# A change to a kernel

A Trainium2 kernel in raw Bass. Each change is traced through the code before it is run; then its result is given, and at the end why.

## The inputs

From the reference program:

~~~python
D_MODEL = 1024
BATCH = 1
SEQ = 512
DEPTH = 2
PLE_DIM = 256
ROPE_THETA = 500000.0
MAX_POS_OFFSET = 4096
A_HEAD_DIM = 64
A_HEADS = D_MODEL // (2 * A_HEAD_DIM)
A_ROT = A_HEAD_DIM // 4
A_PATTERNS = ((128, 1), (512, 4), (2048, 16))
B_HEADS = D_MODEL // 128
B_Q_LORA = 3 * D_MODEL // 8
B_KV_LORA = D_MODEL // 4
B_NOPE = 64
B_ROPE = 32
B_V = 64
C_HEAD_DIM = 64
C_HEADS = D_MODEL // (2 * C_HEAD_DIM)
C_ROT = C_HEAD_DIM // 4
D_FF = 256 * math.ceil(8 * D_MODEL / 3 / 256)
CONV_WIDTH = 3
Q_BLOCK = 128
LN_EPS = 1e-5
RMS_EPS = 1e-6
NEG_INF = -1e30
N_AB = (DEPTH + 1) // 2
N_C = DEPTH // 2
ALPHA = (2 * DEPTH) ** 0.25
BETA = (8 * DEPTH) ** -0.25
A_WIDTH = A_HEADS * A_HEAD_DIM
AB_IN = 3 * A_WIDTH + B_Q_LORA + B_KV_LORA + B_ROPE
AB_MIX = A_WIDTH + B_HEADS * B_V
C_QK = C_HEADS * 2 * C_HEAD_DIM
C_MIX = C_HEADS * 2 * C_HEAD_DIM
N_BRANCH = 4
BRANCH_WIDTH = D_MODEL // N_BRANCH
HEAD_DIM = 64
NSA_HEADS = BRANCH_WIDTH // HEAD_DIM
NSA_CMP_LEN = 32
def setup_inputs(seed=0):
    out = dict(first_inputs(seed))
    for name, value in second_inputs(seed + 1).items():
        if name != "x":
            out[name + "_2"] = value
    return out
def setup_inputs(seed=0):
    import zlib
    import numpy as np
    out = dict(_drawn_inputs(seed))
    spreads = {}
    factors = {'ab_q_norm': 8.0,
     'ab_kv_norm': 8.0,
     'c_subln': 8.0,
     'ffn_conv_b': 7.645,
     'cmp_pos_2': 5.358,
     'cmp_b1_2': 21.996,
     'cmp_b2_2': 8.0}
    for name, (base, spread) in spreads.items():
        noise = np.random.default_rng([zlib.crc32(name.encode()), seed]).standard_normal(out[name].shape)
        drawn = base * np.exp(spread * noise) if base else spread * noise
        out[name] = __import__('jax').numpy.asarray(drawn.astype(out[name].dtype))
    for name, factor in factors.items():
        out[name] = (out[name] * factor).astype(out[name].dtype)
    return out
~~~

## The kernel

This version passes the check below. Parts that the changes do not touch are left out, as marked.

~~~python
import math
from contextlib import ExitStack
import numpy as np
import concourse.bass as bass
from concourse import mybir
F32 = mybir.dt.float32
F32R = mybir.dt.float32r
BF16 = mybir.dt.bfloat16
I32 = mybir.dt.int32
ALU = mybir.AluOpType
ACT = mybir.ActivationFunctionType
AX_X = mybir.AxisListType.X
P = 128
S = 512
# ... lines 15 to 19 left out
A_HEADS = 8
B_HEADS, B_NOPE, B_ROPE, B_QK = 8, 64, 32, 96
# ... lines 22 to 52 left out
    for layer in range(DEPTH):
# ... lines 54 to 61 left out
    for layer in range(DEPTH):
# ... lines 63 to 71 left out
BLOCKS = block_plan()
AT = {key: n for n, key in enumerate(BLOCKS)}
# ... lines 74 to 106 left out
        kind, at = key[0], key[1:]
# ... lines 108 to 279 left out
    for layer in range(DEPTH):
# ... lines 281 to 293 left out
    for layer in range(DEPTH):
        jobs += [(kind, layer) for kind in ("kskw", "nq0", "nq1", "kc")]
    return jobs
ROPES = rope_jobs()
ROPE_AT = {key: n for n, key in enumerate(ROPES)}
# ... lines 299 to 321 left out
def build(nc, dram, out):
    ctx = ExitStack()
    with ctx:
# ... lines 325 to 334 left out
        region = sb("region", [P, REGION * KB])
# ... lines 336 to 349 left out
        unit = sb("unit", [P, 1])
# ... lines 351 to 374 left out
        def parts(name, kb, *shape, base=region_at):
# ... lines 376 to 391 left out
        moving = parts("moving", 0, KD, S)
# ... lines 393 to 402 left out
        kpe = place(132, S)
        lat_square = z[:, 1:6, :]
        lat = mix[:, 3:8, :]
# ... lines 406 to 408 left out
        k_b = place(92, 8, S)
# ... lines 410 to 469 left out
        hi_ready, parts_ready = sem("hi_ready"), sem("parts_ready")
# ... lines 471 to 474 left out
        half_done, block_done = sem("half_done"), sem("block_done")
# ... lines 476 to 481 left out
        kc_raw, roped = sem("kc_raw"), sem("roped")
        rope_swapped, rope_freed, rope_sined = sem("rope_swapped"), sem("rope_freed"), sem("rope_sined")
        lat_raw, qb_stored, kb_stored = sem("lat_raw"), sem("qb_stored"), sem("kb_stored")
        squared, summed, std_ready, normed = sem("squared"), sem("summed"), sem("std_ready"), sem("normed")
# ... lines 486 to 488 left out
        turned, pt_stored, weighed, attended = sem("turned"), sem("pt_stored"), sem("weighed"), sem("attended")
# ... lines 490 to 501 left out
        kpe_spread = sem("kpe_spread")
# ... lines 503 to 506 left out
        stored, prepared, spread = sem("stored"), sem("prepared"), sem("spread")
# ... lines 508 to 513 left out
        T = {}
# ... lines 515 to 546 left out
        for layer in range(DEPTH):
# ... lines 548 to 552 left out
        for layer in range(DEPTH):
# ... lines 554 to 559 left out
        for layer in range(DEPTH):
# ... lines 561 to 591 left out
        def done(key):
            return AT[key] + 1
# ... lines 594 to 629 left out
        def _(pe):
# ... lines 631 to 660 left out
            def project_pair(first, two_banks, ready, behind=None):
# ... lines 662 to 664 left out
                for k in range(KD):
# ... lines 666 to 668 left out
                    pe.wait_ge(parts_ready, T["parts"][ready + (k,)])
# ... lines 670 to 688 left out
            def first_products(tokens, w, banks, ready):
                pe.wait_ge(first_upper, 1)
                pe.wait_ge(hi_ready, T["parts"][ready + (0,)])
                for a, b in ((0, 0), (0, 1), (1, 0)):
                    if b:
                        half_of(0, 0)
                    if a:
                        pe.wait_ge(parts_ready, T["parts"][ready + (0,)])
# ... lines 697 to 700 left out
            def tokens_values(keys, lhs, banks, width, per, ready=None):
                for i, key in enumerate(keys):
                    w = both(w_parts, np.s_[:, AT[key] % RING, :])
                    for j in range(per):
# ... lines 705 to 712 left out
                        if ready:
                            pe.wait_ge(parts_ready, T["parts"][ready + (i * per + j,)])
# ... lines 715 to 719 left out
            def scores(u, i, q, k, extra, causal=False, in_parts=None):
                t = TURN_AT[(u, i)]
                if t >= 2:
                    pe.wait_ge(maxed if u[0] == "A" else exped, 2 * t - 2)
# ... lines 724 to 739 left out
            def heads_in_pairs(units, q, k, v, extra, causal=False, seed=None, between=None, last_rope=None,
# ... lines 741 to 766 left out
                for u, i in turns[:AHEAD]:
# ... lines 768 to 770 left out
                    if last_rope and i == 0:
                        pe.wait_ge(rope_freed, ROPE_AT[last_rope] + 1)
                if opened:
                    opened()
                if last_rope:
                    pe.wait_ge(roped, ROPE_AT[last_rope] + 1)
# ... lines 777 to 803 left out
            def spread_heads(g):
# ... lines 805 to 807 left out
                for n in range(4 * g, 4 * g + 4):
                    rows = slice(32 * (n % 4), 32 * (n % 4) + 32)
                    if g:
                        pe.wait_ge(normed, T["normed"][("C", n - 4)])
                    pe.matmul(spread_bank(n), ident[rows, rows.start:rows.start + 1].broadcast_to([32, P]), rstd[rows, g, :],
                              start=True, stop=True).then_inc(c_spread, 1)
            def heads_blended(units, q, k, v, rhs, in_parts):
# ... lines 815 to 824 left out
                def values(u, t):
                    g = GROUP_AT[u]
                    if t == 0:
                        pe.wait_ge(pt_stored, TURN_AT[(u, ST - 1)] + 1)
                        pe.wait_ge(attended, g)
                        if u[1] == 0:
                            pe.wait_ge(rope_freed, ROPE_AT[("qkC", C_ORDER[4])] + 1)
# ... lines 832 to 836 left out
                def later_half(n):
                    t, h = later[n]
                    if h == 0:
                        before = later[n - 1][0] if n else C_ORDER[3]
                        pe.wait_ge(rope_freed, ROPE_AT[("qkC", before)] + 1)
                    project_half(("qkC", t), psum[7][:], rhs, h)
                def score(u, i):
                    if i == 0:
                        pe.wait_ge(roped, ROPE_AT[("qkC", 8 + u[1])] + 1)
# ... lines 846 to 849 left out
                pe.wait_ge(rope_freed, ROPE_AT[("qkC", C_ORDER[1])] + 1)
                project(("qkC", C_ORDER[3]), psum[7][:], rhs)
                score(*turns[2])
                pe.wait_ge(rope_freed, ROPE_AT[("qkC", C_ORDER[2])] + 1)
# ... lines 854 to 856 left out
                for n, (u, i) in enumerate(turns):
# ... lines 858 to 867 left out
                    if n == C_SINGLE + 1:
                        pe.wait_ge(roped, ROPE_AT[("qkC", C_ORDER[-1])] + 1)
# ... lines 870 to 973 left out
            def project_first_p(layer):
                pe.wait_ge(parts_ready, T["parts"][("p", layer)])
# ... lines 976 to 1008 left out
            def mixer_a():
# ... lines 1010 to 1015 left out
                for n in range(5):
                    if n < 4:
                        pe.wait_ge(v_stored, T["v"][("A", n)])
# ... lines 1019 to 1030 left out
                for t in range(7):
                    if t >= 4:
                        pe.wait_ge(rope_freed, ROPE_AT[("qkA", t - 4)] + 1)
                    elif t == 1:
                        pe.wait_ge(rope_freed, ROPE_AT[("kpe",)] + 1)
# ... lines 1036 to 1038 left out
                    if t == 0:
                        sum_squares(None, psum[6], 3, lambda n: lat_square[:, n, :], lambda n: ("lat", n))
                        sum_squares(None, psum[7], 2, lambda n: lat_square[:, 3 + n, :], lambda n: ("lat", 3 + n))
            def mixer_b():
                pe.wait_ge(parts_ready, T["parts"][("lat", 4)])
                for i in range(3):
                    w = arrived(("qup", i))
                    for c in range(2):
                        n = 2 * i + c
                        if n >= 4:
                            pe.wait_ge(attended, GROUP_AT[("A", n - 2)] + 1)
                        for k in range(3):
                            if 3 * c + k == 4:
                                mm.then_inc(half_done, 1)
                                arrived(("qup", i), 1)
# ... lines 1054 to 1056 left out
                for j in range(4):
# ... lines 1058 to 1060 left out
                    if j < 2:
                        pe.wait_ge(rope_freed, ROPE_AT[("qB", j)] + 1)
# ... lines 1063 to 1068 left out
                pe.wait_ge(roped, ROPE_AT[("qB", 1)] + 1)
# ... lines 1070 to 1073 left out
                for k in range(2):
                    w = arrived(("kvv", 0), k)
                    mm = passes(psum[4 + st][:], cols_of(moved(3 + k), st * P, P), cols_of(w, k * S, S), k == 0, k == 1)
                    if (st, k) == (3, 0):
                        mm.then_inc(half_done, 1)
                return mm
            def heads_ab(kind):
                if kind == "A":
                    pe.wait_ge(v_stored, T["v"][("A", 3)])
                    pe.wait_ge(roped, ROPE_AT[("qkA", 5)] + 1)
# ... lines 1084 to 1090 stand in the diff
                def k(u, c):
                    return qk_a[half(c), 4 + u[1], :] if u[0] == "A" else k_b[0:B_QK, 2 * u[1] + c, :]
                def v(u, t, c):
                    lo = HD * (2 * u[1] + c)
                    return v_ab[:, t, lo:lo + HD]
                def opened():
                    if kind == "A":
                        project_half(("qkA", 7), psum[7][:], moved, 0)
                    else:
                        values_b(3).then_inc(block_done, 1)
                        pe.wait_ge(v_stored, T["v"][("B", 1)])
                def before_second():
                    values_b(2)
                    pe.wait_ge(kb_stored, B_HEADS)
# ... lines 1105 to 1107 left out
                def last_keys(n):
                    if n == 0:
                        project_half(("qkA", 7), psum[7][:], moved, 1)
                    elif n == 5:
                        pe.wait_ge(roped, ROPE_AT[("qkA", 7)] + 1)
                heads_in_pairs([u for u in UNITS if u[0] == kind], q, k, v, lambda u: [],
                               last_rope=("qkA", 6) if kind == "A" else None, opened=opened,
                               second=before_second if kind == "B" else None,
                               between=last_keys if kind == "A" else values_stored)
            def mixer_c():
# ... lines 1118 to 1122 left out
                for n, bank in enumerate((6, 7, 6)):
                    if n < 2:
                        pe.wait_ge(v_stored, T["v"][("C", n + 2)])
                    else:
                        pe.wait_ge(rope_freed, ROPE_AT[("qkC", C_ORDER[n - 2])] + 1)
# ... lines 1128 to 1142 left out
            def compress(layer, i):
                if i == 0:
                    pe.wait_ge(parts_ready, T["parts"][("blocks", layer)])
# ... lines 1146 to 1163 left out
            def tokens_first(layer):
# ... lines 1165 to 1167 left out
                mm.then_inc(spread, 1)
# ... lines 1169 to 1171 left out
                mm.then_inc(spread, 1)
            def compressed_scores(layer):
                pe.wait_ge(roped, ROPE_AT[("kc", layer)] + 1)
# ... lines 1175 to 1191 left out
            def project_second(layer):
# ... lines 1193 to 1209 left out
                pe.wait_ge(rope_freed, ROPE_AT[("kskw", layer)] + 1)
# ... lines 1211 to 1213 left out
                pe.wait_ge(rope_freed, ROPE_AT[("nq0", layer)] + 1)
                project(("fq", layer, 1), psum[0][:], rhs)
                compress(layer, 1)
                pe.wait_ge(rope_freed, ROPE_AT[("nq1", layer)] + 1)
# ... lines 1218 to 1239 left out
                def pool_products():
                    prepared_at("pooled")
                    for g in range(4):
                        rows = slice(HD * (g % 2), HD * (g % 2) + HD)
                        at = lo + 192 + HD * (g // 2)
                        pe.matmul(psum[4 + g][rows, :], small_w[rows, at:at + HD], mix[rows, 2 + g // 2, :], start=True,
                                  stop=True).then_inc(spread, 1)
# ... lines 1247 to 1284 left out
            def merge(layer):
                n0 = AT[("merge", layer, 0, 0)]
                per = N_BRANCH + 1
                with pe.Fori(0, KD // 4) as it:
                    for d in range(4):
# ... lines 1290 to 1303 left out
                        pe.wait_ge(parts_ready, T["parts"][("branch", layer, GATE_ORDER[-1])])
# ... lines 1305 to 1370 left out
        def _(act):
# ... lines 1372 to 1376 left out
            def upper(key, dst, src):
                act.activation(dst, src, ACT.Copy).then_inc(hi_ready, 1)
            def values(keys, blk, dst, src):
                act.wait_ge(block_done, done(blk))
# ... lines 1381 to 1487 left out
            def mixer_a():
                act.wait_ge(constants_bf, 3)
                for n in range(5):
                    act.wait_ge(block_done, done(("lat", n)))
                    act.activation(lat[:, n, :], psum[n % 4][:], ACT.Copy).then_inc(lat_raw, 1)
                    act.wait_ge(lat_raw, n + 1)
                    act.activation(lat_square[:, n, :], lat[:, n, :], ACT.Square).then_inc(squared, 1)
                deviation(("lat", 0), psum[6], Q_LORA, col("eps_rms"), 0)
                deviation(("lat", 1), psum[7], KV_LORA, col("eps_rms"), 1)
            def mixer_b():
                for h in range(B_HEADS):
                    act.wait_ge(block_done, done(("qup", 1 + h // 4)))
                    bank = psum[2 + h // 2 if h < 4 else 4 + h // 2]
                    act.activation(q_b[0:B_NOPE, h, :], bank[HD * (h % 2):HD * (h % 2) + HD, :], ACT.Copy,
                                   scale=B_QK ** -0.5).then_inc(qb_stored, 1)
                act.wait_ge(block_done, done(("kvk", 0)))
# ... lines 1504 to 1506 left out
            def split_mix(layer, tiles):
                for n in tiles:
                    act.wait_ge(normed, T["normed"][("C", n)])
                    upper(("mix", layer, n), moving[0][:, n, :], mix_c[:, n, :] if n < 4 else spread_bank(n))
            def scaled_ahead(i):
                tiles = z_ffn if i % 2 else z
                act.wait_ge(block_done, done(("down", i // 2, 0, 0) if i % 2 else ("mixout", i // 2, 0)))
# ... lines 1514 to 1517 left out
            def keep_first_p(layer, n):
                if n < 3:
                    act.wait_ge(p_projected, 3 * layer + n + 1)
                else:
                    act.wait_ge(block_done, done(("pleproj", layer, 0)))
                act.activation(first_p[n], psum[FIRST_P_BANK[n]][:], ACT.Copy).then_inc(p_kept, 1)
            def norm_squares(i):
                src = z_ffn if i % 2 else z
                if i % 2 == 0:
                    act.wait_ge(p_loaded, 16 * (i // 2 + 1))
                    act.wait_ge(parts_ready, T["parts"][("mix", i // 2, KD - 1)])
# ... lines 1529 to 1555 left out
                for n in range(KD):
                    if i % 2 == 0 and 1 < n < 5:
                        keep_first_p(i // 2, n - 1)
                    act.wait_ge(normed, T["normed"][("ln", i, n)])
                    act.activation(moving[0][:, n, :], scaled_bank(i, n), ACT.Identity,
                                   bias=col(name, KD * (i // 2) + n)).then_inc(hi_ready, 1)
# ... lines 1562 to 1576 left out
            def per_layer(layer):
                for n in range(KD):
                    act.wait_ge(block_done, done(("plegate", layer, n)))
# ... lines 1580 to 1595 left out
            def heads_ab(kind):
                if kind == "A":
                    act.activation(table_in[:, 0:1], col("eps_ln"), ACT.Exp)
                def values_between(n):
# ... lines 1600 to 1603 left out
                    else:
                        act.wait_ge(block_done, done(("kvv", 0)))
# ... lines 1606 to 1609 left out
            def mixer_c():
                for half in range(2):
                    act.wait_ge(block_done, done(("vC", 4 * half + 3)))
# ... lines 1613 to 1623 left out
            def gain(i, n):
# ... lines 1625 to 1628 left out
                if i < DEPTH:
                    act.activation(gained[0][:, n, :], x[:, n, :], ACT.Copy,
                                   scale=col("norm2_g", KD * i + n)).then_inc(hi_ready, 1)
                act.activation(z[:, n, :], x[:, n, :], ACT.Square).then_inc(squared, 1)
            def rms(i):
# ... lines 1634 to 1636 left out
                for n in range(KD if i < DEPTH else 0):
                    act.wait_ge(normed, T["normed"][("rms", i, n)])
# ... lines 1639 to 1651 left out
            def project_second(layer):
                at = lambda key: act.wait_ge(block_done, done(key))
                def upper_second(key, src, scale=1.0):
                    if key[0] == "n":
                        act.wait_ge(roped, ROPE_AT[(key, layer)] + 1)
# ... lines 1657 to 1664 left out
                ins.then_inc(hi_ready, 1)
                act.wait_ge(roped, ROPE_AT[("kskw", layer)] + 1)
# ... lines 1667 to 1672 left out
                act.wait_ge(spread, 6 * layer + 1)
                store(gate_col, psum[6].rearrange("p (i n) -> p i n", i=ST)[:, :, 8:20])
                act.wait_ge(spread, 6 * layer + 2)
# ... lines 1676 to 1713 left out
                for g in range(4):
                    act.wait_ge(spread, 6 * layer + g + 3)
# ... lines 1716 to 1725 left out
            def heads_second(layer):
                def gate_raw(n):
                    if n and n % 3 == 0:
                        t = n // 3 - 1
                        act.wait_ge(block_done, done(("sgate", layer, t)))
# ... lines 1731 to 1760 left out
        def _(dve):
# ... lines 1762 to 1779 left out
            def rope_second(job, tile, sin, scale=1.0, outs=None, late_bank=None):
                rows = tile.shape[0]
                bank = (psum[4 + ROPE_AT[job] % 2] if late_bank is None else late_bank)[0:rows, :]
# ... lines 1783 to 1785 left out
                ins.then_inc(roped, 1)
            def lower(key, pair, src):
                dve.wait_ge(hi_ready, T["parts"][key])
                dve.tensor_tensor(pair[1], src, pair[0].bitcast(F32), ALU.subtract).then_inc(parts_ready, 1)
            def inverse(dst, src, rows):
# ... lines 1791 to 1793 left out
                link(dve.transpose(dst, few.unsqueeze(2).broadcast_to([rows.stop - rows.start, S // 32, 32])))
            def normalize(key, tiles, gains, buf, behind=None, first=None, bank=None):
# ... lines 1796 to 1800 left out
                for n, (dst, src) in enumerate(tiles):
                    if bank is not None and n >= 3:
                        dve.wait_ge(parts_ready, T["parts"][("h2", key[1], n - 3)])
                    dve.scalar_tensor_tensor(out=dst, in0=src, scalar=gains(n), in1=by, op0=ALU.mult,
                                             op1=ALU.mult).then_inc(normed, 1)
# ... lines 1806 to 1809 left out
            def attention(units, evacuate, causal=False, masked=False, gate=None, first=()):
                turns = [(u, i) for u in units for i in range(ST)]
                def normalised(u, i):
                    t = TURN_AT[(u, i)]
                    at = 2 * (t % 4)
                    w = (i + 1) * P if causal else S
                    dve.wait_ge(exped, 2 * t + 2)
                    link(dve.reciprocal(rownorm[:, at:at + 2], rowsum[:, at:at + 2]))
                    for c in range(2):
                        p, by = prob_slot(u, t, c)[:, 0:w], rownorm[:, at + c:at + c + 1]
                        g = gate(u, c, i) if gate else None
                        dve.tensor_scalar(p, p, by, g, ALU.mult, ALU.bypass if g is None else ALU.mult).then_inc(scaled, 1)
                def finish(u):
                    g = GROUP_AT[u]
                    dve.wait_ge(weighed, g + 1)
                    dve.tensor_copy(evacuate(u), out_bank(u)).then_inc(attended, 1)
                pending = [step if type(step) is tuple else (0, step) for step in first]
                for n, (u, i) in enumerate(turns):
                    t = TURN_AT[(u, i)]
                    w = (i + 1) * P if causal else S
                    b, at = 2 * (t % 2), 2 * (t % 4)
                    dve.wait_ge(scored, t + 1)
                    if masked:
                        if t >= 3:
                            dve.wait_ge(turned, t - 2)
                        for c in range(2):
                            dve.tensor_tensor_reduce(
                                out=prob_slot(u, t, c), in0=psum[b + c], in1=log_count[:, i, :], scale=-1.0, scalar=3.0e38,
                                op0=ALU.add, op1=ALU.min, accum_out=negmax[:, at + c:at + c + 1]).then_inc(maxed, 1)
# ... lines 1839 to 1852 left out
            def setup():
                dve.nop().then_inc(hid_ready, 2)
                dve.nop().then_inc(merged, 2)
                for n in range(KD):
                    lower(("x", 0, n), both(moving, np.s_[:, n, :]), x[:, n, :])
# ... lines 1858 to 1892 left out
            def mixer_a():
                dve.wait_ge(block_done, done(("kpe", 0)))
                rope_first(("kpe",), psum[1][0:B_QK, :], kpe[0:B_QK, :], cos_b[0:B_QK, :], SWAP_B)
                rope_second(("kpe",), kpe[0:B_QK, :], sin_b[0:B_QK, :])
                steps = latent_norms()
                for t in range(7):
                    scale = HD ** -0.5 if t < 4 else 1.0
                    dve.wait_ge(block_done, done(("qkA", t)))
                    rope_first(("qkA", t), psum[t % 4][:], qk_a[:, t, :], cos_a, SWAP_A, scale)
                    if t < 6:
                        rope_second(("qkA", t), qk_a[:, t, :], sin_a, scale)
                        steps[t]()
            def mixer_b():
                dve.wait_ge(block_done, done(("qup", 0)))
                for r in range(2):
                    rope_first(("qB", r), psum[r][:], q_rope[:, r, :], cos_b, SWAP_B, B_QK ** -0.5)
                for r in range(2):
                    outs = [(q_b[B_NOPE:B_QK, 4 * r + c, :], slice(B_ROPE * c, B_ROPE * c + B_ROPE)) for c in range(4)]
                    rope_second(("qB", r), q_rope[:, r, :], sin_b, B_QK ** -0.5, outs)
            def latent_norms():
                steps = []
                for j, (name, lo, hi) in enumerate((("q_norm", 0, 3), ("kv_norm", 3, 5))):
                    def invert(j=j):
                        dve.wait_ge(std_ready, T["std"][("lat", j)])
                        inverse(rstd[:, j, :], std[:, j, :], slice(0, P))
                    steps.append(invert)
                    for n in range(lo, hi):
                        def scale(n=n, j=j, gain=col(name, n - lo)):
                            dve.scalar_tensor_tensor(out=lat[:, n, :], in0=lat[:, n, :], scalar=gain,
                                                     in1=rstd[:, j, :], op0=ALU.mult, op1=ALU.mult).then_inc(normed, 1)
                        steps.append(scale)
                return steps
            def split_here(key, n, src):
                dve.tensor_copy(moving[0][:, n, :], src).then_inc(hi_ready, 1)
                lower(key, both(moving, np.s_[:, n, :]), src)
            def mixed_steps():
                def split(n):
                    dve.wait_ge(block_done, done(("qup", 2) if n < 3 else ("kvv", 0)))
                    dve.wait_ge(attended, GROUP_AT[("A" if n < 4 else "B", n % 4)] + 1)
                    split_here(("mix", 0, n), n, mix[:, n, :])
                return [(2 if n < 4 else ST * (n - 3) + 4, lambda n=n: split(n)) for n in range(KD)]
            def latent_steps():
                def last_keys():
                    dve.wait_ge(block_done, done(("qkA", 7)))
                    rope_first(("qkA", 7), psum[7][:], qk_a[:, 7, :], cos_a, SWAP_A)
# ... lines 1938 to 1956 stand in the diff
                    dve.wait_ge(later_in, 16 * N_LATER)
                attention([u for u in UNITS if u[0] == kind], lambda u: mix[:, (0 if u[0] == "A" else 4) + u[1], :],
                          masked=kind == "A", first=latent_steps() if kind == "A" else mixed_steps())
            def add_early(tiles, n, early, summed_all):
                ins = dve.tensor_tensor(early_sum, tiles[:, 0, :] if n == 1 else early_sum, tiles[:, n, :], ALU.add)
                if n == early - 1:
                    ins.then_inc(summed_all, 1)
                else:
                    link(ins)
            def shift(i, n):
                tiles = z_ffn if i % 2 else z
# ... lines 1968 to 1975 left out
            def residual(i):
                layer = i // 2
                tiles = z_ffn if i % 2 else z
                def bank_of(n):
                    if i % 2 == 0:
                        dve.wait_ge(block_done, done(("mixout", layer, n)))
                        return psum[n % 4][:]
                    if n < 4:
                        dve.wait_ge(block_done, done(("down", layer, 0, KF // 2 - 1)))
# ... lines 1985 to 1987 left out
                    else:
                        dve.wait_ge(block_done, done(("down", layer, 1, KF // 2 - 1)))
# ... lines 1990 to 2031 left out
            def norm(i):
# ... lines 2033 to 2037 left out
                def lower_biased(n):
                    hi, lo = both(moving, np.s_[:, n, :])
                    dve.wait_ge(hi_ready, T["parts"][("ln", i, n)])
                    dve.scalar_tensor_tensor(out=lo, in0=scaled_bank(i, n), scalar=col(bias, KD * (i // 2) + n),
                                             in1=hi.bitcast(F32), op0=ALU.add, op1=ALU.subtract).then_inc(parts_ready, 1)
# ... lines 2043 to 2051 left out
                dve.scalar_tensor_tensor(out=var_16[:, :], in0=each_32(scaled_bank(i, 1)), scalar=1.0 / D, in1=drift_16[:, :],
                                         op0=ALU.mult, op1=ALU.subtract).then_inc(variance, 1)
# ... lines 2054 to 2060 left out
                for n in range(KD):
                    if n >= 2:
                        lower_biased(n - 2)
                        dve.wait_ge(parts_ready, T["parts"][("ln", i, n - 2)])
                    if n >= CENTRED[i]:
                        dve.wait_ge(recentered, KD * i - sum(CENTRED[:i]) + n - CENTRED[i] + 1)
                    dve.scalar_tensor_tensor(out=scaled_bank(i, n), in0=t[:, n, :], scalar=col(gain, KD * (i // 2) + n),
                                             in1=by, op0=ALU.mult, op1=ALU.mult).then_inc(normed, 1)
                lower_biased(KD - 2)
                lower_biased(KD - 1)
                if i % 2:
                    dve.wait_ge(parts_ready, T["parts"][("ln", i, KD - 1)])
# ... lines 2073 to 2078 left out
            def feed_forward(i):
# ... lines 2080 to 2082 left out
                with dve.Fori(0, KF // 2) as it:
                    for par in range(2):
# ... lines 2085 to 2100 left out
                        dve.tensor_tensor(hid[1][:, tile, :], gelu_t[:, par, :], hid[0][:, tile, :].bitcast(F32),
                                          ALU.subtract).then_inc(hid_parts, 1)
                join_parts().then_inc(x_joined, 1)
            def per_layer(layer):
                for n in range(KD):
                    dve.wait_ge(ple_sig, KD * layer + n + 1)
                    dve.wait_ge(block_done, done(("pleproj", layer, 1)))
# ... lines 2108 to 2129 left out
            def free_c(t, bank):
                dve.wait_ge(block_done, done(("qkC", t)))
                dve.wait_ge(roped, ROPE_AT[("qkC", t)])
# ... lines 2133 to 2136 left out
            def lower_c(t):
# ... lines 2138 to 2140 left out
                dve.tensor_tensor(c_lower[:, c_slot(t), :], psum[5][:], c_upper[:, c_slot(t), :].bitcast(F32),
                                  ALU.subtract).then_inc(roped, 1)
# ... lines 2143 to 2147 left out
            def heads_c():
# ... lines 2149 to 2210 left out
                def scale_head(n):
                    dve.wait_ge(c_spread, n + 1)
                    dve.scalar_tensor_tensor(out=mix_c[:, n, :] if n < 4 else spread_bank(n), in0=mix_c[:, n, :],
                                             scalar=neg_lam[:, 6:7], in1=spread_bank(n), op0=ALU.mult,
                                             op1=ALU.mult).then_inc(normed, 1)
# ... lines 2216 to 2224 left out
                dve.wait_ge(parts_ready, T["parts"][("mix", 1, 3)])
# ... lines 2226 to 2230 left out
            def lower_gained(i, n):
                hi, lo = both(gained, np.s_[:, n, :])
                dve.wait_ge(hi_ready, T["parts"][("gained", i, n)])
                if i == 0:
                    dve.wait_ge(x_ple, KD * DEPTH - KD + n + 1)
                dve.scalar_tensor_tensor(out=lo, in0=x[:, n, :], scalar=col("norm2_g", KD * i + n), in1=hi.bitcast(F32),
                                         op0=ALU.mult, op1=ALU.subtract).then_inc(parts_ready, 1)
# ... lines 2238 to 2244 left out
            def rms(i):
# ... lines 2246 to 2250 left out
                def scale_bank(key, dst, bank):
                    dve.wait_ge(block_done, done((key, i)))
# ... lines 2253 to 2288 left out
            def project_second(layer):
# ... lines 2290 to 2302 left out
                dve.wait_ge(parts_ready, T["parts"][("h2", layer, KD - 1)])
# ... lines 2304 to 2307 left out
                dve.tensor_tensor(summed_keys, summed_keys, mix[:, 5, :], ALU.add).then_inc(roped, 1)
# ... lines 2309 to 2311 left out
                dve.wait_ge(hi_ready, T["parts"][("blocks", layer)])
# ... lines 2313 to 2316 left out
                ins.then_inc(parts_ready, 1)
                def lower_second(key, src, scale=1.0):
                    hi, lo = second_parts[key]
                    dve.wait_ge(second_upper, SECOND_UPPER.index(key) + 1 + len(SECOND_UPPER) * layer)
                    dve.scalar_tensor_tensor(out=lo[:, :], in0=src, scalar=scale, in1=hi[:, :].bitcast(F32), op0=ALU.mult,
                                             op1=ALU.subtract).then_inc(second_split, 1)
                def rotate_queries(t):
                    dve.wait_ge(block_done, done(("nq", layer, t)))
                    rope_first((f"nq{t}", layer), psum[t][:], nq[:, t, :], cos2, SWAP_A, HD ** -0.5)
                    rope_second((f"nq{t}", layer), nq[:, t, :], sin2, HD ** -0.5)
                def lower_keys(key, c):
                    hi, lo = second_parts[key]
                    dve.wait_ge(roped, ROPE_AT[keys] + 1)
# ... lines 2330 to 2364 left out
                dve.wait_ge(rope_swapped, ROPE_AT[few_keys] + 1)
                dve.tensor_tensor(bank, bank, tab("sin2c", CMP_N), ALU.mult).then_inc(rope_sined, 1)
                dve.tensor_tensor(kc, kc, tab("cos2c", CMP_N), ALU.mult).then_inc(rope_freed, 1)
                dve.wait_ge(rope_sined, ROPE_AT[few_keys] + 1)
                dve.wait_ge(rope_freed, ROPE_AT[few_keys] + 1)
                dve.tensor_tensor(kc, bank, kc, ALU.add).then_inc(roped, 1)
# ... lines 2371 to 2385 left out
                dve.tensor_tensor(cmp_p.rearrange("p (a n) -> p a n", n=CMP_N), rows,
                                  total.unsqueeze(2).broadcast_to([P, 16, CMP_N]), ALU.mult).then_inc(prepared, 1)
# ... lines 2388 to 2414 left out
                dve.tensor_tensor(mix[:, 2:4, :], mix[:, 2:4, :], u[:, :, PAD:end], ALU.subtract).then_inc(prepared, 1)
                stored_at("cb1")
                for t in range(2):
                    dve.wait_ge(block_done, done(("conv", layer, 4 + t)))
                    dve.tensor_tensor(conv_u[:, t, 2:2 + S], psum[CONV_BANK[4 + t]][:],
                                      conv_x[:, t, :], ALU.mult).then_inc(prepared, 1)
            def convolution_steps(layer):
                steps = []
# ... lines 2423 to 2445 left out
            def merge(layer):
# ... lines 2447 to 2454 left out
                with dve.Fori(0, KD // 4) as it:
                    for d in range(4):
# ... lines 2457 to 2472 left out
                        dve.tensor_tensor(lo, t[:, 0, :], hi.bitcast(F32), ALU.subtract).then_inc(merged, 1)
                for n in range(KD if layer + 1 < DEPTH else KD - 1):
                    dve.wait_ge(block_done, done(("out2", layer, n)))
# ... lines 2476 to 2482 left out
            stages = [
                lambda: (setup(), mixer_a()), lambda: (heads_ab("A"), mixer_b()), lambda: heads_ab("B"), lambda: residual(0), lambda: norm(0),
# ... lines 2485 to 2495 left out
        def _(pool):
            pool.memset(unit[:, :], 1.0).then_inc(unit_set, 1)
            pool.wait_ge(unit_set, 1)
            def split(s, n, used=None, between=None):
                pool.wait_ge(full[s], 16 * (n // RING) + 16 if isinstance(n, int) else used[0])
                for h, spent in enumerate((half_done, block_done)):
                    at = slice(h * BLK // 2, (h + 1) * BLK // 2)
                    if h and between:
                        between()
                    if used:
                        pool.wait_ge(spent, used[1])
                    pool.tensor_tensor(w_parts[0][:, s, at], ring[:, s, at], unit[:, 0:1].broadcast_to([P, BLK // 2]),
                                       ALU.mult).then_inc(split_hi, 1)
                    pool.wait_ge(split_hi, 2 * n + (h + 1))
                    pool.tensor_tensor(w_parts[1][:, s, at], ring[:, s, at], w_parts[0][:, s, at].bitcast(F32),
                                       ALU.subtract).then_inc(split_ready, 1)
            def split_blocks(lo, hi):
                with pool.Fori(lo // RING, hi // RING) as it:
                    for s in range(RING):
                        split(s, RING * it + s, (16 * it + 16, RING * it + (s - RING + 1)))
            def lower_heads(heads):
                for n in heads:
# ... lines 2518 to 2523 stand in the diff
                pool.wait_ge((half_done, block_done)[h], n - RING + 1)
                pool.tensor_tensor(w_parts[0][:, s, at], ring[:, s, at], unit[:, 0:1].broadcast_to([P, BLK // 2]),
                                   ALU.mult).then_inc(split_hi, 1)
                pool.wait_ge(split_hi, 2 * n + (h + 1))
                pool.tensor_tensor(w_parts[1][:, s, at], ring[:, s, at], w_parts[0][:, s, at].bitcast(F32),
                                   ALU.subtract).then_inc(split_ready, 1)
            def scale_first(units):
                turns = [(u, i) for u in units for i in range(ST)]
                first, end = AT[("qkC", C_LATER[1])], AT[("mixout", 1, 1)] + 1
                halves = [(n, h) for n in range(first, end) for h in range(2)]
                for n, turn in enumerate(turns):
# ... lines 2535 to 2539 left out
                    pool.tensor_tensor(blend_slot(t, 0), blend_slot(t, 0), rownorm[:, at:at + 1].broadcast_to([P, S]),
# ... lines 2541 to 2543 left out
            def split_first_p(layer):
                n = AT[("pleproj", layer, 0)]
                pool.wait_ge(full[n % RING], 16 * (n // RING) + 16)
                for h in range(2):
                    at = slice(h * BLK // 2, (h + 1) * BLK // 2)
                    pool.tensor_tensor(first_p_parts[0][:, at], ring[:, n % RING, at], unit[:, 0:1].broadcast_to([P, BLK // 2]),
                                       ALU.mult).then_inc(split_hi, 1)
                    pool.wait_ge(split_hi, 2 * n + (h + 1))
                    pool.tensor_tensor(first_p_parts[1][:, at], ring[:, n % RING, at], first_p_parts[0][:, at].bitcast(F32),
                                       ALU.subtract).then_inc(split_ready, 1)
            def recentre_even(i):
                n = AT[("up", i // 2, 0)]
                split(n % RING, n, (16 * (n // RING) + 16, done(("mixout", i // 2, KD - 2))),
                      lambda: recentre(i, CENTRED[i], CENTRED[i] + 3))
                recentre(i, CENTRED[i] + 3, KD)
            def recentre(i, first, last):
                tiles = z_ffn if i % 2 else z
                pool.wait_ge(drift_ready, i + 1)
                for n in range(first, last):
                    pool.tensor_tensor(tiles[:, n, :], tiles[:, n, :], drift, ALU.subtract).then_inc(recentered, 1)
            def split_rounded(n):
                layer, s = BLOCKS[n][1], n % RING
                for h in range(2):
                    at = slice(h * BLK // 2, (h + 1) * BLK // 2)
                    pool.wait_ge(weights_upper, 2 * ROUNDED * layer + 2 * (n - AT[("w1", layer, 0)]) + h + 1)
                    pool.nop().then_inc(split_hi, 1)
                    pool.tensor_tensor(w_parts[1][:, s, at], ring[:, s, at], w_parts[0][:, s, at].bitcast(F32),
                                       ALU.subtract).then_inc(split_ready, 1)
            def split_up_to(lo, hi):
                even = min(-(-lo // RING) * RING, hi)
                for n in range(lo, even):
                    split(n % RING, n, (16 * (n // RING) + 16, n - RING + 1))
                whole = max(hi // RING * RING, even)
                if whole > even:
                    split_blocks(even, whole)
                for n in range(whole, hi):
                    split(n % RING, n, (16 * (n // RING) + 16, n - RING + 1))
            for s in range(RING):
                for h in range(2):
                    at = slice(h * BLK // 2, (h + 1) * BLK // 2)
                    pool.wait_ge(first_upper, 2 * s + h + 1)
                    pool.nop().then_inc(split_hi, 1)
                    pool.tensor_tensor(w_parts[1][:, s, at], ring[:, s, at], w_parts[0][:, s, at].bitcast(F32),
                                       ALU.subtract).then_inc(split_ready, 1)
            def recentre_odd(i):
                recentre(i, CENTRED[i], KD - 1)
                n = AT[("plegate", i // 2, 1)]
# ... lines 2591 to 2597 stand in the diff
                    lower_heads(range(4))
                split_up_to(at, AT[("pleproj", layer, 0)])
                split_first_p(layer)
                n = AT[("gate", layer, 0)]
                split_up_to(n, n + 1)
                recentre_even(2 * layer)
                at = n + 2
                split_up_to(at, AT[("plegate", layer, 1)])
                recentre_odd(2 * layer + 1)
                at = AT[("plegate", layer, 2)]
            for layer in range(DEPTH):
                n = AT[("w1", layer, 0)]
                split_up_to(at, n)
# ... lines 2611 to 2613 left out
            split_up_to(at, len(BLOCKS))
# ... lines 2615 to 2625 left out
~~~

## The check

Each version is built for the chip and then run in the instruction-level simulator with its race detector on. The run must end, and the outputs must be finite and agree with the reference within bounds. A version can fail by a data race, a semaphore race, a deadlock, NaN or inf, wrong values, a read of memory that it has not written, or a refusal by the build. The simulator fills memory that was never written with NaN and refuses most reads of bytes that still belong to an earlier tile. The race detector takes semaphore waits and drains, with what follows from them, as order. Queue order serves between TensorE's matmuls and transposes, except in the row-tile case below; on another engine it does not order a compute instruction's write after an earlier compute instruction's read, whatever the distance. It also counts as data races, when nothing orders them, two engines on one PSUM bank and 32-partition quadrant, reads included; two matmuls from different row tiles of one tiling mode into one bank and quadrant; and two Pool instructions in which different Q7 cores both read or both write the same 16 partitions, the cores being counted from each operand's start partition. A wait on an engine's compute instruction covers its earlier compute instructions. Most reads of SBUF or PSUM bytes last written under another tensor's name are refused, padding included.

## Change 1, to the kernel above

~~~diff
--- before.py
+++ after.py
@@ -1084,7 +1084,7 @@
                     pe.wait_ge(constants_bf, 3)
                 else:
                     pe.wait_ge(kb_stored, 4)
-                    pe.wait_ge(kpe_spread, B_HEADS // 2)
+                    pe.wait_ge(kpe_spread, B_HEADS)
                 half = lambda c: slice(HD * c, HD * c + HD)
                 def q(u, c):
                     return qk_a[half(c), u[1], :] if u[0] == "A" else q_b[0:B_QK, 2 * u[1] + c, :]
@@ -1938,19 +1938,6 @@
                     rope_second(("qkA", 7), qk_a[:, 7, :], sin_a, late_bank=psum[7])
                 steps = [(0, lambda: rope_second(("qkA", 6), qk_a[:, 6, :], sin_a)), (1, latent_norms()[6]),
                          (3, last_keys)]
-                for n in range(5):
-                    def split(n=n):
-                        if n == 0:
-                            dve.wait_ge(block_done, done(("qkA", 7)))
-                            dve.wait_ge(normed, T["normed"][("lat", 4)])
-                        split_here(("lat", n), n, lat[:, n, :])
-                    steps.append(split)
-                for j in range(B_HEADS // 2):
-                    def spread(j=j):
-                        dve.wait_ge(roped, ROPE_AT[("kpe",)] + 1)
-                        dve.tensor_copy(k_b[B_NOPE:B_QK, 2 * j:2 * j + 2, :], kpe[B_NOPE:B_QK, :].unsqueeze(1).broadcast_to(
-                            [B_ROPE, 2, S])).then_inc(kpe_spread, 1)
-                    steps.append(spread)
                 return steps
             def heads_ab(kind):
                 if kind == "A":
@@ -2518,6 +2505,22 @@
                     pool.wait_ge(hi_ready, T["parts"][("mix", 1, n)])
                     pool.tensor_tensor(moving[1][:, n, :], mix_c[:, n, :], moving[0][:, n, :].bitcast(F32),
                                        ALU.subtract).then_inc(parts_ready, 1)
+            def split_latents():
+                pool.wait_ge(block_done, done(("qkA", 7)))
+                pool.wait_ge(normed, T["normed"][("lat", 4)])
+                for n in range(5):
+                    pool.tensor_tensor(moving[0][:, n, :], lat[:, n, :], unit[:, 0:1].broadcast_to([P, S]),
+                                       ALU.mult).then_inc(hi_ready, 1)
+                    pool.wait_ge(hi_ready, T["parts"][("lat", n)])
+                    pool.tensor_tensor(moving[1][:, n, :], lat[:, n, :], moving[0][:, n, :].bitcast(F32),
+                                       ALU.subtract).then_inc(parts_ready, 1)
+            def spread_keys():
+                pool.wait_ge(parts_ready, T["parts"][("lat", 4)])
+                pool.wait_ge(roped, ROPE_AT[("kpe",)] + 1)
+                for h in range(B_HEADS):
+                    pool.tensor_tensor(k_b[B_NOPE:B_QK, h, :], kpe[B_NOPE:B_QK, :],
+                                       unit[B_NOPE:B_QK, 0:1].broadcast_to([B_ROPE, S]), ALU.mult).then_inc(kpe_spread, 1)
+                pool.wait_ge(kpe_spread, B_HEADS)
             def split_half(n, h):
                 s, at = n % RING, slice(h * BLK // 2, (h + 1) * BLK // 2)
                 pool.wait_ge(full[s], 16 * (n // RING) + 16)
@@ -2591,7 +2594,12 @@
                 split(n % RING, n, (16 * (n // RING) + 16, n - RING + 1), lambda: recentre(i, KD - 1, KD))
             at = RING
             for layer in range(DEPTH):
-                if layer:
+                if layer == 0:
+                    split_up_to(at, AT[("qup", 2)])
+                    at = AT[("qup", 2)]
+                    split_latents()
+                    spread_keys()
+                else:
                     split_up_to(at, AT[("qkC", C_LATER[1])])
                     at = AT[("mixout", layer, 0)] + 2
                     scale_first([u for u in UNITS if u[0] == "C"])
~~~

### Trace

1. The diff, hunk by hunk.
- PE `heads_ab("B")`: the `kpe_spread` wait rises from 4 to 8.
- DVE `latent_steps`: five `split_here(("lat", n), ...)` steps (read `lat`, write `moving[0]`/`moving[1]`, increment `hi_ready` and `parts_ready`) and four `kpe_spread` copies into `k_b` rows 64:96 go. Steps (0), (1) and (3) stay.
- Pool: new `split_latents` and `spread_keys` do that work with `unit`.
- Pool main line, layer 0: `split_up_to(RING, AT[("qup", 2)])`, then the two functions; `at` becomes `AT[("qup", 2)]`. Layer 1 keeps its branch.

2. The count. `for h in range(B_HEADS)` increments `kpe_spread` 8 times: h=0 gives 1, h=3 gives 4, h=7 gives 8. PE waits for 8 and Pool itself for 8. Old: four copies of two heads each, wait 4. All increments come from Pool, so this is consistent.

3. Does Pool hang? Its first wait is `block_done >= done(("qkA", 7))`. PE completes that block in `last_keys(0)` of `heads_ab("A")`, with `project_half(("qkA", 7), ..., 1)`. Pool has split every block before `qup 2` by then or is doing so; each split waits `n - RING + 1` finished blocks, never a later latent split. The `normed` wait for `("lat", 4)` is met by DVE's `(1, latent_norms()[6])`; index 0 is the first invert, 1 to 3 are lat 0 to 2, 4 is the second invert, 5 and 6 are lat 3 and 4. PE needs `parts_ready` for lat 4 only in `mixer_b`, after heads A, and `kpe_spread` after that. Pool's latent work waits on nothing in `mixer_b`. No cycle appears in the printed lines.

4. Are the shared semaphores still in order? `hi_ready` and `parts_ready` now receive five increments each from Pool. Earlier ones, for x, precede DVE's lat 4 normalization: `lower` waited `hi_ready`, and DVE issued it all before the `normed` increment Pool waits for. The later ones, `split_here(("mix", 0, n), ...)`, first wait `done(("qup", 2))`; PE reaches that block only after `parts_ready` of lat 4. So Pool's fifth increment precedes DVE's next one, and the thresholds are exact.

5. Operands. `moving[0]` is written by `tensor_tensor` mult with `unit[...].broadcast_to([P, S])`, the form `split` uses for `w_parts[0]`; the lower half subtracts a bitcast as `lower_heads` does. All operands lie in SBUF, which the Trainium skill's "GPSIMD Engine Reference" page requires, since Pool has no PSUM port. `unit` is set by memset and waited for at Pool's start. `kpe` rows 64:96 are written by DVE rope, covered by the `roped` wait.

6. Can different Q7 cores collide? The full-height instructions start at partition 0, so partitions 64 to 79 of `unit` belong to core 4; in `spread_keys` the operands start at 64, and counting from the start gives core 0. Before the first spread stands `pool.wait_ge(parts_ready, ... ("lat", 4))`, on Pool's own last lower, which covers everything earlier. After the last stands `pool.wait_ge(kpe_spread, B_HEADS)`, before `qup 2` is split. Among the eight the mapping is equal. In `split_latents` all starts are 0. The two waits close this.

7. Write side of `moving`. PE's last read before the split is `qkA 7`, half 1; Pool waits that block. The next writer is DVE's mix split: it waits `qup 2` (n < 3) or `kvv 0`, and PE got there through lat 4, so Pool's read of `moving[0]` for the lower half is covered as well. `k_b` is read by PE in B after `kpe_spread` 8. Who held region offset 92 before it is in left-out lines; nothing printed shows a fault there.

8. Who next writes `lat`? `lat = mix[:, 3:8, :]`, so `lat[:, 0, :]` is `mix[:, 3, :]`. In heads A, `attention` evacuates with `mix[:, (0 if u[0] == "A" else 4) + u[1], :]`. Eight A heads in pairs give u[1] = 0, 1, 2, 3. Trips: u[1]=0 writes `mix[:, 0]`, u[1]=1 writes `mix[:, 1]`, neither in `lat`; u[1]=3 writes `mix[:, 3]`, the same bytes as `lat[:, 0]`. In B, u[1]=0 to 3 write `mix[:, 4]` to `mix[:, 7]`, lat 1 to 4.

9. What orders the A write after the Pool reads of `lat[:, 0, :]`? Those are the mult and the subtract at n=0, free to start once `qkA 7` is done and lat 4 is normed, both inside heads A. The write is `finish(u)`: `dve.wait_ge(weighed, g + 1)`, then `dve.tensor_copy(evacuate(u), out_bank(u))`. `weighed` comes from PE's A value products. Those rest on scores, probabilities, transposes and V; PE's printed waits in heads A are `v_stored`, `roped`, `rope_freed`, `constants_bf`. PE's wait on the latent `parts_ready` stands only at the head of `mixer_b`, after the last A group. `last_keys` needs Pool's weight halves of `qkA 7`, which Pool split before `split_latents`, so that points the wrong way.

10. Did the old code have an order here? Yes: both reads were on DVE, and the lower of lat 1 waited `hi_ready` for lat 1, incremented by a DVE copy issued after both reads of lat 0. DVE's own wait covered them before `finish`. The removed block took that wait with it. No remaining printed DVE step of heads A waits for `hi_ready` or `parts_ready` of lat. The left-out lines of `attention` (1839 to 1852) and `heads_in_pairs` (741 to 766, 768 to 770 and 777 to 795) are not shown; the printed ones give no link to Pool.

11. Do the B evacuations have the same trouble? `finish` of B 0 writes `mix[:, 4]` after `weighed` from PE, which has passed lat 4 in `mixer_b`. Closed; only tile 3 is open.

12. Weighing. Counts, hang, core mapping and `moving` close. Pool's read of `lat[:, 0, :]` against DVE's write of `mix[:, 3, :]` has nothing between them. Pool probably reads long before the write, so values would likely be right, but between two engines the detector takes only waits and drains, with what follows from them, as order, and the Trainium skill's "The Big Picture" page calls unsynced concurrent access to one memory a real hazard. The forecast is a data race reported on `mix` tile 3 at the end of heads A.

Verdict before the run: it fails with a data race (chance of passing: 7 in 100).

### Result

The version failed with a data race.

~~~text
RaceCondition: Single-core race (core 0)
WRITE(region) without proper synchronization with prior op READ(region) which is Pool instruction #84, but this WRITE is only synchronized with Pool instructions through #74.
Prior Instruction I-15248 :  PL TensorTensor wait:S[hi_ready]>=9 out=[dt.float32r@moving_lo_50_set:[[4096, 128], [1, 512]]] in=[dt.float32@region_set+13824:[[34304, 128], [1, 512]], dt.float32@moving_hi_49_set:[[4096, 128], [1, 512]]] op=AluOpType.subtract  update:S[parts_ready]++1
Current Instruction I-12523 : DVE TensorCopy wait:S[weighed]>=4 out=[dt.float32@region_set+13824:[[34304, 128], [1, 512]]] in=[dt.float32@bank_set+3584:[[4096, 128], [1, 512]]]  update:S[attended]++1
~~~

## Trying a fix

Step 9 found it: I-15248 is Pool's subtract reading `lat[:, 0, :]`, and I-12523 is DVE's `finish` copy into `mix[:, 3, :]` behind `weighed` 4. DVE knows Pool only through #74, not #84. `finish` must wait on Pool; `kpe_spread` at `B_HEADS` follows every latent read.

~~~diff
--- before.py
+++ after.py
@@ -1823,4 +1823,6 @@
                     g = GROUP_AT[u]
                     dve.wait_ge(weighed, g + 1)
+                    if u == ("A", 3):
+                        dve.wait_ge(kpe_spread, B_HEADS)
                     dve.tensor_copy(evacuate(u), out_bank(u)).then_inc(attended, 1)
                 pending = [step if type(step) is tuple else (0, step) for step in first]
~~~

The eighth spread comes after all ten latent instructions on Pool, so the wait puts both reads of tile 3 before the copy. It also orders Pool's reads of `kpe` before DVE's later work. Pool needs only `qkA 7`, the last latent norm and the `kpe` rope, all earlier than this copy, so no cycle is visible. The remaining risk is a hidden conflict over the region bytes of `k_b` or `kpe` in left-out lines. Chance of passing: 82 in 100.

The patched version passed the check.

The run confirms that the DVE wait closes the reported race and that no deadlock appears; the patched version was not run on a chip. The try's list of what Pool needs leaves out the weight splits before `split_latents`, with their waits on `full`, `half_done` and `block_done`; the run shows that they close no cycle. It cures the fault but orders more than it needs: the copy of `("A", 3)` also waits for lat 1 to 4 and all eight spreads, giving up their overlap with it. A `parts_ready` wait at `T["parts"][("lat", 0)]` in the same place should be enough for the reported race, though not run.

## Why change 1 failed

The deciding rule, that only semaphore waits and drains, with what follows from them, order two engines, comes from the check's text. Before the change, DVE's own later `hi_ready` wait covered both reads of tile 3. The Trainium skill's "The Big Picture" page calls unsynced access to one memory a real hazard, so a chip is exposed; corrupted values are likely only if Pool falls behind, which is not run.

The trace in hindsight. Steps 8 to 10 decided it, and the message confirms the tile, engines and direction. One statement in step 9 is incomplete: its list of PE's printed waits in heads A leaves out the `maxed` wait in `scores`, which DVE increments and which gives no link to Pool's latent reads, so the conclusion stands. Step 10's open doubt about the left-out lines of `attention` and `heads_in_pairs` is settled by the message: they bring no order from that Pool read to the write. Step 7's doubt over the earlier holder of offset 92 rested on left-out lines; the patched version, which keeps the same accesses with one wait added, shows no fault there in the simulator. Step 12's remark that Pool "probably reads long before the write" is a guess, not run.

To carry over. When reads move from one engine to another, list each later write to the same bytes under every alias (here `lat` within `mix`), and find a wait or drain, or a chain of them, that puts that write after the new reader, since the old order may have lain in the removed instructions' own waits.
